# A change to a kernel

A Trainium2 kernel in raw Bass. Each change is traced through the code before it is run; then its result is given, and at the end why.

## The inputs

From the reference program:

~~~python
D_MODEL = 1024
BATCH = 1
SEQ = 256
DEPTH = 1
D_MIX = D_MODEL
D_S5 = D_MIX // 2
S5_GROUP = 16
N_S5_GROUPS = D_S5 // S5_GROUP
S5_STATE = 64
D_GDN = D_MIX - D_S5
GDN_HEAD_DIM = 128
N_GDN_HEADS = D_GDN // GDN_HEAD_DIM
CONV_WIDTH = 4
CHUNK = 64
D_IN = D_S5 + 4 * D_GDN + 2 * N_GDN_HEADS
N_EXPERT_GROUPS = 4
EXPERTS_PER_GROUP = 8
N_EXPERTS = N_EXPERT_GROUPS * EXPERTS_PER_GROUP
TOP_K_IN_GROUP = 2
D_EXPERT = D_MODEL // 4
N_MOD = 6
EPS = 1e-6
DEPTH_2 = 4
N_MIXERS = 3
N_A = (DEPTH_2 + 2) // 3
N_B = (DEPTH_2 + 1) // 3
N_C = DEPTH_2 // 3
D_FF = 2816
NEG_INF = -1e30
HEADS_A = 16
HEAD_DIM_A = D_MODEL // HEADS_A
LEFT_CHUNKS = 8
BAND = (LEFT_CHUNKS + 1) * CHUNK
REL_CLIP = 128
GMLP_CHUNK = 128
D_GATE = D_MODEL
GMLP_GROUPS = 8
GMLP_GROUP_DIM = D_GATE // GMLP_GROUPS
HEADS_C = 8
HEAD_DIM_C = D_MODEL // (2 * HEADS_C)
Q_BLOCK = 128
_drawn_inputs = setup_inputs
def setup_inputs(seed=0):
    out = dict(first_inputs(seed))
    for name, value in second_inputs(seed + 1).items():
        if name != "x":
            out[name + "_2"] = value
    return out
def setup_inputs(seed=0):
    import zlib
    import numpy as np
    out = dict(_drawn_inputs(seed))
    spreads = {}
    factors = {'norm1_g': 3.311,
     'lam_re': 64.0,
     's5_b_re': 4.045,
     's5_b_im': 2.887,
     's5_c_re': 3.217,
     's5_c_im': 3.653,
     'b_glu': 41.285,
     'gdn_norm_g': 3.7,
     'b_ln_g_2': 3.595,
     'b_ln_b_2': 3.162,
     'c_lambda_2': 2.888,
     'norm2_g': 5.974}
    for name, (base, spread) in spreads.items():
        noise = np.random.default_rng([zlib.crc32(name.encode()), seed]).standard_normal(out[name].shape)
        drawn = base * np.exp(spread * noise) if base else spread * noise
        out[name] = jnp.asarray(drawn.astype(out[name].dtype))
    for name, factor in factors.items():
        out[name] = (out[name] * factor).astype(out[name].dtype)
    return out
~~~

## The kernel

This version passes the check below. Parts that the changes do not touch are left out, as marked.

~~~python
import math
from contextlib import ExitStack
import numpy as np
import concourse.bass as bass
from concourse import mybir
F32 = mybir.dt.float32
F32R = mybir.dt.float32r
ALU = mybir.AluOpType
ACT = mybir.ActivationFunctionType
AX = mybir.AxisListType.X
P = 128
D = 1024
T = 256
KD = D // P
NT = T // P
# ... lines 16 to 22 left out
LAYERS = 4
KINDS = [i % 3 for i in range(LAYERS)]
# ... lines 25 to 62 left out
class Plan:
# ... lines 64 to 66 left out
    def add(self, name, *counts):
# ... lines 68 to 79 left out
def build(nc, a, out):
    ctx = ExitStack()
    sems = {}
    def S(name):
        if name not in sems:
            sems[name] = ctx.enter_context(nc.semaphore(name))
        return sems[name]
    def sb(name, shape, dt=F32):
        return ctx.enter_context(nc.sbuf_tensor(name, shape, dt))
    with ctx:
# ... lines 90 to 92 left out
        x = sb("x", [P, NT, D])
        act_f = sb("act_f", [P, KD, T])
        act_hi = sb("act_hi", [P, KD, T], F32R)
        act_lo = sb("act_lo", [P, KD, T], F32R)
# ... lines 97 to 113 left out
        psum = ctx.enter_context(nc.psum_tensor("psum", [P, 8, 512], F32))
# ... lines 115 to 118 left out
        def col(name, k=0, n=1):
            at = COLS[name][0] + k
            return cols[:, at:at + n]
# ... lines 122 to 136 left out
        def split_hi(act, s, n):
# ... lines 138 to 140 left out
            act.activation(whi[s][:], raw[s][:], ACT.Copy).then_inc(hi_ready[s], 1)
# ... lines 142 to 150 left out
        def proj_t(pe, s, bank, act_k=KD, m0=0, ms=2, k_cols=256, act0=None):
            hi, lo = slab_views(s, 2048 // k_cols)
            for m in range(ms):
                for k in range(act_k):
                    if act0 is not None and m == 0 and k % 2 == 0:
                        pe.wait_ge(S("act_lo"), act0 + 2 + k // 2 + 1)
                    c = (m0 + m) * P
# ... lines 158 to 169 stand in the diff
                    last.then_inc(first_done, 1)
            return last
        ss_pre, ss_post = small[:, 0:2 * NT], small[:, 16:16 + 2 * NT]
        r_pre, r_post = small[:, 8:8 + NT], small[:, 24:24 + NT]
        HALF = D // 2
        def pre_act(act, n):
            for t in range(NT):
                for h in range(2):
# ... lines 178 to 193 left out
                    act.activation(junk[:, h * HALF:(h + 1) * HALF], x[:, t, h * HALF:(h + 1) * HALF], ACT.Square,
                                   scale=D ** -0.5, accum_out=ss_pre[:, 2 * t + h:2 * t + h + 1]).then_inc(S("pre_sums"), 1)
# ... lines 196 to 201 left out
        def rstd(pool, out_ap, in_ap, scale, eps, sem):
            power(pool, out_ap, pool.tensor_scalar(out_ap, in_ap, scale, eps, ALU.mult, ALU.add), sem)
        def rstd_of_halves(pool, out_ap, means, eps, sem):
            power(pool, out_ap, pool.tensor_scalar(out_ap, means[:, 0:1], means[:, 1:2], eps, ALU.add, ALU.add), sem)
# ... lines 206 to 211 left out
        PIECES = ((0, 0, 4, 4), (0, 4, 4, 5), (1, 0, 2, 6), (1, 2, 2, 7), (1, 4, 2, 0), (1, 6, 2, 1))
        N_PIECES = len(PIECES)
        gain_row = act_f[:, 0:4, :].rearrange("p k t -> p (k t)")
        def gain_load(pool, n, sem, count):
            pool.wait_ge(S(sem), count)
            pool.dma_start(gain_row, a["gains"][n - 2:n - 1, :].to_broadcast([P, D])).then_inc(S("gain_loaded"), 16)
        def act_before(n_act):
            first = [0, N_PIECES, N_PIECES + 4]
            if n_act < 3:
                return first[n_act]
            l, i = divmod(n_act - 3, 4)
            return 2 * N_PIECES + 4 + l * (3 * N_PIECES + 4) + (0, N_PIECES, 2 * N_PIECES, 2 * N_PIECES + 4)[i]
        def pre_pe(pe, n):
            for t, k0, nk, bank in PIECES:
                pe.wait_ge(S("normed"), 2 * NT * n + 2 * t + k0 // 4 + 1)
                for c in range(nk):
                    k = k0 + c
                    last = pe.transpose(psum[:, bank, c * P:(c + 1) * P], normed_rows(n, t)[:, k * P:(k + 1) * P], ident)
# ... lines 230 to 233 left out
        def pre_rows_dve(dve, n, between=None):
            for t in range(NT):
# ... lines 236 to 238 left out
                for h in range(2):
                    hs = slice(h * HALF, (h + 1) * HALF)
# ... lines 241 to 247 left out
        def pre_dve(dve, n, n_act):
            for q, piece in enumerate(PIECES):
                dve.wait_ge(S("act_hi"), act_before(n_act) + q + 1)
                _, _, nk, bank = piece
                whole = act_piece(act_f, piece) if n < 2 else th_view(psum[:, bank, 0:nk * P])
                dve.tensor_tensor(act_piece(act_lo, piece), whole, act_piece(act_hi, piece).bitcast(F32), ALU.subtract)\
                   .then_inc(S("act_lo"), 1)
        def pre_hi_act(act, n, n_act):
            for q, piece in enumerate(PIECES):
                act.wait_ge(S("transposed"), N_PIECES * n + q + 1)
                _, _, nk, bank = piece
                act.activation(act_piece(act_hi, piece), th_view(psum[:, bank, 0:nk * P]), ACT.Copy).then_inc(S("act_hi"), 1)
        def pre_mod_act(act, n, n_act, n_f, scales, shifts):
            def modulated(q):
                act.wait_ge(S("transposed"), N_PIECES * n + q + 1)
                t, k0, nk, bank = PIECES[q]
                for c in range(nk):
                    k = k0 + c
                    last = act.activation(act_f[:, k, t * P:(t + 1) * P], psum[:, bank, c * P:(c + 1) * P], ACT.Identity,
                                          bias=shifts(k), scale=scales(k))
                last.then_inc(S("act_f"), nk // 2)
            f_count = 8 * n_f
            modulated(0)
            for q, piece in enumerate(PIECES):
# ... lines 272 to 274 left out
                act.wait_ge(S("act_f"), f_count)
                act.activation(act_piece(act_hi, piece), act_piece(act_f, piece), ACT.Copy).then_inc(S("act_hi"), 1)
        def split_dve(dve, n_act):
            for q in range(4):
                dve.wait_ge(S("act_hi"), act_before(n_act) + q + 1)
                dve.tensor_tensor(act_lo[:, 2 * q:2 * q + 2, :], act_f[:, 2 * q:2 * q + 2, :],
                                  act_hi[:, 2 * q:2 * q + 2, :].bitcast(F32), ALU.subtract).then_inc(S("act_lo"), 1)
        def split_act(act, n_act, n_f):
            for q in range(4):
                act.wait_ge(S("act_f"), 8 * n_f + 2 * q + 2)
# ... lines 285 to 292 left out
            def done(ins):
                ins.then_inc(S(name), 1)
                count[0] += 1
                eng.wait_ge(S(name), count[0])
# ... lines 297 to 301 left out
        def rep(ap, m):
            return ap.unsqueeze(1).to_broadcast([P, m, ap.shape[1]])
        def y_before(n):
            return 5 + 8 * (n // 3) + (0, 3, 5)[n % 3]
        def y_wait(eng, n, t, h):
            l, part = divmod(n, 3)
            if part == 1:
                if t:
                    eng.wait_ge(slab_used[1], PLAN.base[f"wo{l}"][1] + h + 1)
# ... lines 311 to 316 left out
        def post_act(act, n, f):
            for t in range(NT):
                for h in range(2):
# ... lines 320 to 326 left out
                    act.activation(junk[:, h * HALF:(h + 1) * HALF], acc[:, 2 * t + h, :], ACT.Square, scale=D ** -0.5 / f,
                                   accum_out=ss_post[:, 2 * t + h:2 * t + h + 1]).then_inc(S("post_sums"), 1)
# ... lines 329 to 368 left out
        def h_hi_step(act, b, hb, i):
            act.wait_ge(S("h_raw"), i + (hb + 1))
            act.wait_ge(slab_used[GD], i + b[GD])
            act.activation(h_hi[:].rearrange("p m t -> p (m t)"), h_raw, ACT.Copy).then_inc(S("h_hi"), 1)
        def ff_act(act, name, n, hb, nxt, gates=None):
# ... lines 374 to 386 left out
            act.activation(tail_hi, raw[GD][:], ACT.Copy).then_inc(hi_ready[GD], 1)
            act.wait_ge(S("h_raw"), hb + n)
            act.activation(tail_h_hi[:].rearrange("p m t -> p (m t)"), h_raw, ACT.Copy).then_inc(S("h_hi"), 1)
            head_act(act, nxt, 1)
        def gate_diag(dve, w):
            dve.tensor_tensor(diag[:], rep(ident, NT), w.to_broadcast([P, NT, P]), ALU.mult).then_inc(S("gate_diag"), 1)
        def h_step(dve, b, hb, i, gates):
# ... lines 394 to 397 left out
            else:
# ... lines 399 to 402 left out
                dve.tensor_tensor(v, v, rep(gates, 2), ALU.mult).then_inc(S("h_raw"), 1)
# ... lines 404 to 409 left out
        def ff_dve(dve, name, n, hb, nxt, gates=None):
# ... lines 411 to 427 left out
            head_dve(dve, nxt, 1)
        def ff_up(pe, b, hb, i, gate, act0=None):
# ... lines 430 to 433 left out
            proj_t(pe, GA, g, act0=act0).then_inc(slab_used[GA], 1)
# ... lines 435 to 438 left out
        def ff_down(pe, b, hb, i, first, last):
# ... lines 440 to 446 left out
            for t in range(NT):
                ts = slice(t * P, (t + 1) * P)
                for n in range(2):
                    ns = slice(n * 512, (n + 1) * 512)
# ... lines 451 to 456 left out
        def ff_pe(pe, name, n, hb, n_act, gate=None):
            b = PLAN.base[name]
            ff_up(pe, b, hb, 0, gate, act_before(n_act))
# ... lines 460 to 467 left out
        def head_act(act, name, *which):
            for j in which or range(2):
                if name:
                    split_hi(act, *slab_at(name, j))
        def head_dve(dve, name, *which):
            for j in which or range(2):
                if name:
                    split_lo(dve, *slab_at(name, j))
# ... lines 476 to 486 left out
            eng.wait_ge(slab_used[s], n + 1)
        def cols_pe(pe, name, n0, n1, kind, evac0, act0=None):
            def one(i, s, act0=None):
                pe.wait_ge(lo_ready[s], i + (PLAN.base[name][s] + 1))
                pe.wait_ge(S("proj_evac"), i * 2 + (evac0 + s - 1))
# ... lines 492 to 498 stand in the diff
                one(first, 0, act0)
                one(first, 1)
                first += 1
            with pe.Fori(first, n1 // 2) as i:
                one(i, 0)
                one(i, 1)
        def wo_pe(pe, name, n_act):
            for j in range(4):
                s, n = slab_at(name, j)
                pe.wait_ge(lo_ready[s], n + 1)
                proj_n(pe, s, lambda t: acc[:, 2 * t + j // 2, (j % 2) * T:(j % 2 + 1) * T], S("y_ready") if j % 2 else None,
                       None if j else act_before(n_act))\
                    .then_inc(slab_used[s], 1)
        def wo_act(act, name, nxt):
# ... lines 513 to 515 left out
            head_act(act, nxt, 0)
        def wo_dve(dve, name, nxt, first):
            for j in range(4):
                next_lo(dve, name, j, 4)
            if first:
                head_dve(dve, nxt, 0)
# ... lines 522 to 534 left out
        N_ADA, ADA_FIRST = 6 * D // 256, 2 * D // 256
        mod = arena[:, 0:6 * D]
        ada_tiles = [raw[0][:], raw[1][:], raw[2][:], act_f[:].rearrange("p k t -> p (k t)"), scratch[:, 2048:4096],
# ... lines 538 to 555 left out
        def ada_pe(pe, j):
            b, uses = ada_place(j)
            pe.wait_ge(S(f"ada_loaded{b}"), 16 * uses)
            if 2 <= j < ADA_FIRST:
                pe.wait_ge(S("proj_evac"), j - 1)
# ... lines 561 to 566 left out
        def ada_dve(dve, done, j):
            dve.wait_ge(S("ada_used"), j + 1)
            sem = S("proj_evac" if j < ADA_FIRST else "ada_evac")
            part, c = divmod(j, D // 256)
            if part in (2, 5):
                dve.wait_ge(S("bias_loaded"), 32)
                row = mod[:, j * 256:(j + 1) * 256]
                dve.tensor_tensor(row, row, ada_bank(j), ALU.add).then_inc(sem, 1)
            else:
                dve.tensor_tensor(diag[:], ada_bank(j).rearrange("p (k n) -> p k n", k=2), rep(ident, 2), ALU.mult).then_inc(sem, 1)
# ... lines 577 to 589 left out
        def s5_param_act(act):
            act.wait_ge(S("cols_loaded"), 16)
            act.activation(c_act, col("c", 0, KD), ACT.Silu).then_inc(S("c_act"), 1)
            act.activation(step_s, col("log_step", 0, 16), ACT.Exp).then_inc(S("s5_step"), 1)
# ... lines 594 to 598 left out
        def s5_param_dve(dve, done):
# ... lines 600 to 604 left out
            dve.tensor_tensor(lr_s, col("lam_re", 0, 16), step_s, ALU.mult).then_inc(S("s5_lr"), 1)
# ... lines 606 to 613 left out
            dve.tensor_scalar(k_s, k_s, -1.0, math.pi / 2, ALU.mult, ALU.add).then_inc(S("s5_angle"), 1)
# ... lines 615 to 686 left out
        def w_in_act(act):
            for j in range(10):
                s = j % 2
                cols_used(act, "w_in", j)
                bank = psum[:, 4 + s, :].rearrange("p (m t) -> p m t", m=2)
                if j < 2:
                    act.activation(u[:, 2 * j:2 * j + 2, :], bank, ACT.Copy).then_inc(S("proj_evac"), 1)
                elif j < 8:
# ... lines 695 to 697 left out
                    act.activation(pads[s][:, :, CONV - 1:], bank, ACT.Copy).then_inc(S("proj_evac"), 1)
                else:
                    act.activation(zs[:, 2 * (j - 8):2 * (j - 8) + 2, :], bank, ACT.Silu).then_inc(S("proj_evac"), 1)
                next_hi(act, "w_in", j, 10)
            split_hi(act, GD, PLAN.base["w_glu"][GD])
        def w_in_dve(dve, done):
# ... lines 704 to 706 left out
            for j in range(10):
                if 2 <= j < 8:
                    jj = j - 2
                    dve.wait_ge(S("proj_evac"), ADA_FIRST + j + 1)
# ... lines 711 to 726 left out
        def s5_pe(pe):
            b_re, b_im = (junk[:, i * 512:(i + 1) * 512].rearrange("p (c s) -> p c s", c=CS5) for i in range(2))
            pe.wait_ge(S("s5_b_loaded"), 16)
            def bu(g):
                if g >= 2:
                    pe.wait_ge(S("s5_turned"), g - 1)
                for m in range(2):
                    j = 2 * g + m
                    r, c = 32 * (j % 4), j // 4
                    bank = psum[:, 2 * (g % 2) + m, :]
# ... lines 737 to 739 left out
            pe.wait_ge(S("proj_evac"), ADA_FIRST + 10)
# ... lines 741 to 764 left out
        def s5_dve(dve, done):
# ... lines 766 to 791 left out
            for c in range(CS5):
                y = psum[:, 4 + c % 2, (c // 2) * T:(c // 2 + 1) * T]
                dve.scalar_tensor_tensor(act_f[:, c, :], u[:, c, :], col("s5_d", c), y, ALU.mult, ALU.add).then_inc(S("s5_yd"), 1)
# ... lines 795 to 800 left out
            for m in range(CS5):
                dve.wait_ge(S("glu_gate"), m + 1)
                dve.tensor_tensor(act_f[:, m, :], act_f[:, m, :], sg[:, m, :], ALU.mult).then_inc(S("act_f"), 1)
            ada_dve(dve, done, ADA_FIRST + 9)
        def s5_act(act):
            for q in range(2):
                act.wait_ge(S("s5_yd"), 2 * q + 2)
                act.activation(act_f[:, 2 * q:2 * q + 2, :], act_f[:, 2 * q:2 * q + 2, :], ACT.Gelu_apprx_tanh).then_inc(S("glu_f"), 1)
                act.wait_ge(S("glu_f"), q + 1)
                act.activation(act_hi[:, 2 * q:2 * q + 2, :], act_f[:, 2 * q:2 * q + 2, :], ACT.Copy).then_inc(S("glu_hi"), 1)
# ... lines 811 to 825 left out
        def rows_of(pe, bank, diag_ap, diag_sem, before, sem):
# ... lines 827 to 937 left out
        def gdn_act(act):
# ... lines 939 to 941 left out
            for i in range(2):
                act.wait_ge(S("qkv"), i + 1)
                act.activation(sq[:, i * 1024:(i + 1) * 1024], blk(3 + i), ACT.Square).then_inc(S("qk_sq"), 1)
            act.wait_ge(S("gate_in"), 1)
            act.activation(e_s, e_s, ACT.Exp, scale=-1.0).then_inc(S("gate_exp"), 1)
            act.activation(bg_s, bg_s, ACT.Exp, scale=-1.0).then_inc(S("gate_exp"), 1)
            act.activation(ea_s, col("a_log", 0, TH), ACT.Exp).then_inc(S("gate_exp"), 1)
            act.wait_ge(S("gate_exp"), 1)
            act.activation(e_s, e_s, ACT.Ln, bias=one_col).then_inc(S("gate_ln"), 1)
            act.wait_ge(S("head_sums"), 1)
            act.activation(qk_r, psum[:, 0, 0:16], ACT.Sqrt, bias=eps_col).then_inc(S("head_root"), 1)
# ... lines 953 to 962 left out
            act.activation(nkc, psum[:, 0, :], ACT.Copy, scale=-1.0).then_inc(S("kc_read"), 1)
            act.wait_ge(S("v_new"), 1)
            act.activation(vn0, psum[:, 1, :], ACT.Copy).then_inc(S("vn_read"), 1)
            act.wait_ge(S("state"), 1)
            act.activation(s1, psum[:, 6, :], ACT.Copy).then_inc(S("state_read"), 1)
            act.wait_ge(S("v_new"), 2)
            act.activation(vn1, psum[:, 7, :], ACT.Copy).then_inc(S("vn_read"), 1)
            act.wait_ge(S("gdn_o"), 1)
            act.activation(o_sq, banks(2), ACT.Square).then_inc(S("gdn_sq"), 1)
            act.activation(o_f, banks(2), ACT.Copy).then_inc(S("gdn_of"), 1)
            act.wait_ge(S("head_sums"), 2)
            act.activation(o_r, psum[:, 4, 0:TH], ACT.Sqrt, bias=eps_col, scale=1.0 / DK).then_inc(S("head_root"), 1)
        def gdn_dve(dve, done):
# ... lines 976 to 1032 left out
            dve.tensor_copy(th_view(mt_inv), rep(ident, TH)).then_inc(S("inv_start"), 1)
# ... lines 1034 to 1053 left out
            for h in range(HEADS):
                dve.scalar_tensor_tensor(act_f[:, CS5 + h, :], tok_view(o_f)[:, h, :], col("gdn_g"), zs[:, h, :], ALU.mult, ALU.mult)\
                   .then_inc(S("act_f"), 1)
        def router_pe(pe):
            pe.wait_ge(S("act_f"), 8 * 3)
# ... lines 1059 to 1077 left out
        def router_dve(dve, done):
# ... lines 1079 to 1091 left out
            for t in range(NT):
                ex = lg[:, t, 4:36].rearrange("p (g e) -> p e g", g=N_GROUPS)
                done(dve.tensor_tensor(sel4[:, t, :, :], ex, rep(by(geq, 4)[:, t, :], PER_GROUP), ALU.mult))
            done(dve.reduce_sum(by(sel, 8), sel4, AX))
            best(sel, PER_GROUP, m1, oh1, first[:])
            done(dve.scalar_tensor_tensor(sel, oh1, -3.0e38, sel, ALU.mult, ALU.add))
# ... lines 1098 to 1100 left out
            done(dve.reduce_sum(gden, by(gexp, 4), AX))
            done(dve.reciprocal(gden, gden))
            dve.wait_ge(S("pair_exp"), 1)
            done(dve.tensor_scalar(w1, pair_e, 1.0, None, ALU.add))
# ... lines 1105 to 1109 left out
            done(dve.tensor_tensor(oh1, oh1, oh2, ALU.add))
            for t in range(NT):
                dst = comb[:, t, :].rearrange("p (g e) -> p g e", g=N_GROUPS)
                last = dve.tensor_tensor(dst, bc(by(geq, 4)[:, t, :], PER_GROUP), rep(by(oh1, 8)[:, t, :], N_GROUPS), ALU.mult)
            done(last)
            gate_diag(dve, comb[:, :, 0:1])
        def residual_dve(dve, done, s, used, part, final):
            gate = mod[:, part * D:(part + 1) * D].rearrange("p (b n) -> p b n", b=2)
            for t in range(NT):
# ... lines 1119 to 1123 left out
                dve.tensor_tensor(x[:, t, :], x[:, t, :], xn(t), ALU.add).then_inc(S("moe_x" if final else "x_ready"), 1)
        def final_act(act):
            for t in range(NT):
# ... lines 1127 to 1129 left out
                act.activation(junk, x[:, t, :], ACT.Square, accum_out=f_sum[:, t:t + 1]).then_inc(S("final_sums"), 1)
        def final_pool(pool):
            for t in range(NT):
                pool.wait_ge(S("final_sums"), t + 1)
                rstd(pool, f_rstd[:, t:t + 1], f_sum[:, t:t + 1], 1.0 / D, EPS, S("final_rstd"))
# ... lines 1135 to 1140 left out
        ATT = [l for l in range(LAYERS) if KINDS[l] != 1]
        SC = T + P
        q_a = arena[:, 0:2048].rearrange("p (c t) -> p c t", t=T)
        k_a = arena[:, 2048:4096].rearrange("p (c t) -> p c t", t=T)
        v_a = arena[:, 4096:6144].rearrange("p (t n) -> p t n", t=NT)
# ... lines 1146 to 1150 left out
        TURNS = 8
        lam_p, lam_e, nlam, subg = tiny(2), tiny(2), tiny(1), tiny(1)
        o2, sub_diag = arena[:, 14336:16384], arena[:, 0:2048]
        sub_r = tiny(16)
        def same_before(l):
            return KINDS[:l].count(KINDS[l])
# ... lines 1157 to 1163 stand in the diff
            return 3 + 4 * l + which
        def f_index(l):
            return 3 + l
        def qkv_act(act, l):
            name = f"mix{l}"
            for j in range(12):
# ... lines 1170 to 1180 stand in the diff
            for j in range(n_proj(l)):
                next_lo(dve, name, j, n_proj(l))
        def bias_pool(pool, l):
            n = ATT.index(l)
            pool.wait_ge(S("pre_rstd"), NT * (4 + 3 * l))
            for b in range(4):
# ... lines 1187 to 1190 left out
                if KINDS[l] == 2:
# ... lines 1192 to 1195 left out
                    pool.dma_start(bias_a[s], bass.AP(tensor=tab.tensor, offset=base, ap=[[1, P], [512, 4], [1, T]]))\
                        .then_inc(S(f"bias_in{s}"), 16)
                    pool.wait_ge(S(f"bias_in{s}"), 16 * (bt // 2 + 1))
                    pool.memset(bias_a[s][64:P, :, 192:256], -1e30).then_inc(S("bias_ready"), 1)
            if KINDS[l] == 0:
                pool.wait_ge(S("bias_ready"), 4 * same_before(l) + 4)
# ... lines 1202 to 1208 stand in the diff
                    b = 4 * n + g // 2
                    if KINDS[l] == 0:
                        pe.wait_ge(S("bias_ready"), 4 * same_before(l) + g // 2 + 1)
                    else:
                        pe.wait_ge(S(f"bias_in{b % 2}"), 16 * (b // 2 + 1))
                if gt >= 2:
                    pe.wait_ge(S("exp"), 4 * (gt - 1))
                for hh in range(2):
                    h = 2 * g + hh
                    rs, c, bank = slice((h % 2) * 64, (h % 2 + 1) * 64), h // 2, 2 * (g % 2) + hh
                    bias = bias_a[(4 * n + g // 2) % 2][:, 2 * (g % 2) + hh, :]
                    pe.matmul(psum[:, bank, 0:T], turn, bias, start=True, stop=False)
                    pe.matmul(psum[:, bank, 0:T], q_a[rs, c, P:T], k_a[rs, c, :], start=False, stop=True)
                    pe.matmul(psum[:, bank, T:SC], turn, bias[:, P:T], start=True, stop=False)
                    last = pe.matmul(psum[:, bank, T:SC], q_a[rs, c, 0:P], k_a[rs, c, 0:P], start=False, stop=True)
# ... lines 1224 to 1233 left out
            def out_of(g):
                pe.wait_ge(S("pt"), TURNS * n + g + 1)
                if g >= 2:
                    if KINDS[l] == 0:
                        pe.wait_ge(S("act_f"), 8 * f_index(l) + g - 1)
                    else:
                        pe.wait_ge(S("att_read"), TURNS * same_before(l) + g - 1)
                for hh in range(2):
                    p0, p1 = pt_a[:, hh * SC:hh * SC + T], pt_a[:, hh * SC + T:(hh + 1) * SC]
                    if KINDS[l] == 0:
                        h = 2 * g + hh
                        dst, vs = psum[hh * 64:(hh + 1) * 64, 6 + g % 2, 0:T], slice(h * 64, (h + 1) * 64)
                    else:
                        dst, vs = psum[:, 6 + g % 2, 0:T], slice(g * P, (g + 1) * P)
                    alone = KINDS[l] == 0
                    pe.matmul(dst, v_a[:, 0, vs], p0, start=alone or hh == 0, stop=False)
                    last = pe.matmul(dst[:, P:T], v_a[:, 1, vs], p1, start=False, stop=alone or hh == 1)
                last.then_inc(S("att_o"), 1)
# ... lines 1252 to 1261 stand in the diff
                    out_of(g - 1)
                turned(g)
            out_of(TURNS - 1)
            if KINDS[l] == 2:
                pe.wait_ge(S("att_read"), TURNS * (same_before(l) + 1))
# ... lines 1267 to 1269 left out
        def att_act(act, l):
            n = ATT.index(l)
            if KINDS[l] == 2:
                act.wait_ge(S("lam_sum"), 1)
                act.activation(lam_e, psum[:, 7, 0:2], ACT.Exp).then_inc(S("lam_exp"), 1)
            def exps(g):
# ... lines 1276 to 1279 left out
                for i, ks in enumerate((slice(0, T), slice(T, SC))):
                    for hh in range(2):
                        e = 2 * i + hh
                        act.activation(prob_a[gt % 2][:, hh, ks], psum[:, 2 * (g % 2) + hh, ks], ACT.Exp, bias=mx_a[gt % 2][:, e:e + 1],
                                       accum_out=sum_a[gt % 2][:, e:e + 1]).then_inc(S("exp"), 1)
            def read_out(g):
                act.wait_ge(S("att_o"), TURNS * n + g + 1)
                o = psum[:, 6 + g % 2, 0:T]
                if KINDS[l] == 0:
                    act.activation(act_f[:, g, :], o, ACT.Copy).then_inc(S("act_f"), 1)
                else:
                    act.activation(act_f[:, g, :], o, ACT.Copy)
                    act.activation(o2[:, g * T:(g + 1) * T], o, ACT.Square).then_inc(S("att_read"), 1)
            exps(0)
            exps(1)
            for g in range(TURNS):
                if g in (0, 2):
                    head_act(act, f"wo{l}", g // 2)
                act.wait_ge(S("pt_raw"), TURNS * n + g + 1)
                act.wait_ge(S("att_o"), TURNS * n + g)
                act.activation(pt_a, banks(4, 2)[:, 0:2 * SC], ACT.Copy).then_inc(S("pt"), 1)
# ... lines 1301 to 1305 left out
            if KINDS[l] == 2:
                act.wait_ge(S("head_sums"), same_before(l) + 3)
                act.activation(sub_r, psum[:, 0, 0:16], ACT.Sqrt, bias=eps_col, scale=1.0 / P).then_inc(S("head_root"), 1)
        def att_dve(dve, l, done):
            n = ATT.index(l)
            if KINDS[l] == 2:
                lam = col("lam_c", 0, 4).rearrange("p (a b) -> p a b", b=2)
                dve.tensor_tensor(lam_p, lam[:, :, 0], lam[:, :, 1], ALU.mult).then_inc(S("lam_prod"), 1)
                done(dve.tensor_scalar(subg, col("subln"), 1.0 - LAMBDA_INIT, None, ALU.mult))
                dve.wait_ge(S("lam_exp"), 1)
                done(dve.tensor_tensor(nlam, lam_e[:, 1:2], lam_e[:, 0:1], ALU.subtract))
                done(dve.tensor_scalar(nlam, nlam, LAMBDA_INIT, None, ALU.subtract))
            def maxes(g):
# ... lines 1319 to 1321 left out
                dve.reduce_max(mx[:, 0:2], psum[:, b0:b0 + 2, 0:T], AX)
                done(dve.reduce_max(mx[:, 2:4], psum[:, b0:b0 + 2, T:SC], AX))
                dve.tensor_scalar(mx, mx, -1.0, None, ALU.mult).then_inc(S("nmax"), 1)
            def normalise(g):
# ... lines 1326 to 1329 left out
                if KINDS[l] == 2:
# ... lines 1331 to 1336 left out
            for g in range(TURNS):
                normalise(g)
                if g in (1, 3):
                    head_dve(dve, f"wo{l}", g // 2)
                if g + 2 < TURNS:
                    maxes(g + 2)
            if KINDS[l] == 2:
# ... lines 1344 to 1347 left out
                for h in range(8):
                    dve.scalar_tensor_tensor(act_f[:, h, :], act_f[:, h, :], subg, psum[:, h // 2, (h % 2) * T:(h % 2 + 1) * T], ALU.mult, ALU.mult)\
                       .then_inc(S("act_f"), 1)
        GROUPS = 8
        u_b, v_b = tok_view(arena[:, 0:2048]), arena[:, 2048:4096].rearrange("p (t n) -> p t n", t=NT)
        ws_t, ws_in = th_view(blk(4)), th_view(blk(5))
        w_sum, bs_b, vc_sq = blk(6), blk(8), blk(9)
        v_part = tiny(NT * 4)
        v_mean, v_var, v_rstd = tiny(NT), tiny(NT), tiny(NT)
        def gmlp_loads(pool):
            pool.dma_start(ws_in, a["b_w_s"].rearrange("g t s -> t g s")).then_inc(S("ws_in"), 16)
            pool.dma_start(bs_b, a["b_b_s"].to_broadcast([P, D])).then_inc(S("b_rows"), 16)
# ... lines 1360 to 1369 left out
        def gmlp_pe(pe):
            pe.wait_ge(S("w_part"), GROUPS)
            for t in range(NT):
                pe.wait_ge(S("v_normed"), t + 1)
                for g in range(GROUPS):
                    last = pe.matmul(psum[:, 2 * t + g // 4, (g % 4) * P:(g % 4 + 1) * P], v_b[:, t, g * P:(g + 1) * P], ws_t[:, g, :],
                                     start=True, stop=True)
                    if g % 4 == 3:
                        last.then_inc(S("spatial"), 1)
        def gmlp_act(act, l):
            name = f"mix{l}"
            for j in range(8):
# ... lines 1382 to 1400 stand in the diff
        def gmlp_dve(dve, l, done):
            name = f"mix{l}"
            for j in range(n_proj(l)):
                next_lo(dve, name, j, n_proj(l))
                if j == 0:
                    dve.wait_ge(S("ws_turned"), 1)
                    dve.tensor_tensor(ws_t, th_view(banks(2)), rep(mat("upto"), GROUPS), ALU.mult).then_inc(S("ws_t"), 1)
                if j == 3:
                    dve.wait_ge(S("w_sums"), 1)
                    dve.wait_ge(S("b_rows"), 16)
                    for g in range(GROUPS):
# ... lines 1412 to 1432 stand in the diff
            if r == 2:
                pool.wait_ge(S("x_ready"), 2 * NT)
            elif r > 2:
                pool.wait_ge(S("x_half"), 2 * NT * (r - 2))
            pool.dma_start(rows[:, r % 2, :], a["rows"][r:r + 1, :].to_broadcast([P, D])).then_inc(S(f"row_loaded{r % 2}"), 16)
        @block.sync
        def _(sp):
# ... lines 1440 to 1469 left out
            def layer_ff(l, half_ff):
                wi, wo = a[f"{half_ff}_w_in"], a[f"{half_ff}_w_out"]
                return ff_src(wi, l, 0), ff_src(wi, l, D_FF), ff_row(wo, l)
            def mixer_src(l):
                w = a["b_w_in" if KINDS[l] == 1 else f"{'abc'[KINDS[l]]}_w_qkv"]
# ... lines 1475 to 1478 left out
            for l in range(LAYERS):
                ff_load(sp, f"ff{l}a", FF_STEPS, *layer_ff(l, "ff1"), lambda: cols_load(sp, f"mix{l}", mixer_src(l), 0, 1))
                cols_load(sp, f"mix{l}", mixer_src(l), *range(2, n_proj(l)))
                cols_load(sp, f"wo{l}", lambda j: col_slab(a[f"{'abc'[KINDS[l]]}_w_o"][l // 3], 256 * j), *range(4))
# ... lines 1483 to 1490 left out
        def _(pool):
# ... lines 1492 to 1501 left out
            gain_load(pool, 2, "act_lo", act_before(3))
# ... lines 1503 to 1526 left out
        def _(act):
# ... lines 1528 to 1530 left out
            for part in (2, 5):
                gate = slice(part * D, (part + 1) * D)
                act.dma_start(mod[:, gate], a["b_ada"][:, gate].to_broadcast([P, D])).then_inc(S("bias_loaded"), 16)
# ... lines 1534 to 1547 left out
            head_act(act, "moe", 1)
# ... lines 1549 to 1552 left out
            for l in range(LAYERS):
                pre_act(act, 2 + 3 * l)
                pre_hi_act(act, 2 + 3 * l, act_index(l, 0))
                ff_act(act, f"ff{l}a", FF_STEPS, ff_hb(l, 0), f"mix{l}")
                post_act(act, 3 * l, 0.5)
                pre_act(act, 3 + 3 * l)
                pre_hi_act(act, 3 + 3 * l, act_index(l, 1))
                if KINDS[l] == 1:
# ... lines 1561 to 1564 left out
                split_act(act, act_index(l, 2), f_index(l))
                wo_act(act, f"wo{l}", f"ff{l}b")
                post_act(act, 3 * l + 1, 1.0)
                pre_act(act, 4 + 3 * l)
                pre_hi_act(act, 4 + 3 * l, act_index(l, 3))
                head_act(act, f"ff{l}b", 1)
# ... lines 1571 to 1573 left out
        def _(dve):
# ... lines 1575 to 1582 left out
            head_dve(dve, "w_in", 0)
            pre_dve(dve, 0, 0)
            head_dve(dve, "w_in", 1)
# ... lines 1586 to 1594 left out
            head_dve(dve, "moe", 1)
# ... lines 1596 to 1599 left out
            for l in range(LAYERS):
                pre_rows_dve(dve, 2 + 3 * l)
                pre_dve(dve, 2 + 3 * l, act_index(l, 0))
                ff_dve(dve, f"ff{l}a", FF_STEPS, ff_hb(l, 0), f"mix{l}")
                post_dve(dve, 3 * l, 3 * l + 1)
                pre_rows_dve(dve, 3 + 3 * l)
                pre_dve(dve, 3 + 3 * l, act_index(l, 1))
                if KINDS[l] == 1:
                    gmlp_dve(dve, l, done)
                else:
# ... lines 1610 to 1615 stand in the diff
                pre_dve(dve, 4 + 3 * l, act_index(l, 3))
                head_dve(dve, f"ff{l}b", 1)
                ff_dve(dve, f"ff{l}b", FF_STEPS, ff_hb(l, 1), f"ff{l + 1}a" if l < LAYERS - 1 else None)
                post_dve(dve, 3 * l + 2, 3 * l + 3)
        @block.tensor
        def _(pe):
# ... lines 1622 to 1628 left out
            gdn_pe(pe)
            wo_pe(pe, "w_out", 1)
            pre_pe(pe, 1)
            router_pe(pe)
            ff_pe(pe, "moe", N_EXPERTS, 0, 2, gate_row)
            for l in range(LAYERS):
# ... lines 1635 to 1650 stand in the diff
                ff_pe(pe, f"ff{l}b", FF_STEPS, ff_hb(l, 1), act_index(l, 3))
def kernel(**inputs):
    import concourse.bacc as bacc
    from concourse.bass_utils import run_bass_kernel_spmd
    v = {k: np.asarray(a) for k, a in inputs.items()}
    def chunks(row):
# ... lines 1657 to 1675 left out
    parts = {
# ... lines 1677 to 1684 left out
        "ln_g": chunks(v["b_ln_g_2"][0]), "ln_b": chunks(v["b_ln_b_2"][0]),
# ... lines 1686 to 1692 left out
    gains = v["norm_g_2"][:, [0, 2, 4], :].reshape(-1, D)
    rows = np.concatenate([v["normf_g"][None], v["norm_g_2"][:, [1, 3, 5], :].reshape(-1, D)], 0)
# ... lines 1695 to 1711 left out
    result = nc.dram_tensor("result", (T, D), F32, kind="ExternalOutput").ap()
    build(nc, args, result)
    r = run_bass_kernel_spmd(nc, [feeds], core_ids=[0])
    return r.results[0]["result"].reshape(1, T, D)
~~~

## The check

Each version is built for the chip and then run in the instruction-level simulator with its race detector on. The run must end, and the outputs must be finite and agree with the reference within bounds. A version can fail by a data race, a semaphore race, a deadlock, NaN or inf, wrong values, a read of memory that it has not written, or a refusal by the build. The simulator fills memory that was never written with NaN and refuses most reads of bytes that still belong to an earlier tile. The race detector takes semaphore waits and drains, with what follows from them, as order. Queue order serves between TensorE's matmuls and transposes, except in the row-tile case below; on another engine it does not order a compute instruction's write after an earlier compute instruction's read, whatever the distance. It also counts as data races, when nothing orders them, two engines on one PSUM bank and 32-partition quadrant, reads included; two matmuls from different row tiles of one tiling mode into one bank and quadrant; and two Pool instructions in which different Q7 cores both read or both write the same 16 partitions, the cores being counted from each operand's start partition. A wait on an engine's compute instruction covers its earlier compute instructions. Most reads of SBUF or PSUM bytes last written under another tensor's name are refused, padding included.

## Change 1, to the kernel above

~~~diff
--- before.py
+++ after.py
@@ -158,12 +158,16 @@
                     last = three(pe, psum[:, bank, m * T:(m + 1) * T], (hi[:, k, c:c + P], lo[:, k, c:c + P]),
                                  (act_hi[:, k, :], act_lo[:, k, :]), k == 0, k == act_k - 1)
             return last
-        def proj_n(pe, s, out_of, first_done=None, act0=None):
+        def quarter_of(t, k):
+            return 0 if t or k % 2 else k // 2 + 1
+        def piece_of(t, k):
+            return sum((p[0], p[1]) <= (t, k) for p in PIECES) if (t, k) in [(p[0], p[1]) for p in PIECES] else 0
+        def proj_n(pe, s, out_of, first_done=None, act0=None, part_of=quarter_of):
             hi, lo = slab_views(s, KD)
             for t in range(NT):
                 for k in range(KD):
-                    if act0 is not None and t == 0 and k % 2 == 0:
-                        pe.wait_ge(S("act_lo"), act0 + k // 2 + 1)
+                    if act0 is not None and part_of(t, k):
+                        pe.wait_ge(S("act_lo"), act0 + part_of(t, k))
                     last = three(pe, out_of(t), (act_hi[:, k, t * P:(t + 1) * P], act_lo[:, k, t * P:(t + 1) * P]),
                                  (hi[:, k, :], lo[:, k, :]), k == 0, k == KD - 1)
                 if first_done and t == 0:
@@ -492,7 +496,7 @@
                 if kind == "t":
                     last = proj_t(pe, s, 4 + s, act0=act0)
                 else:
-                    last = proj_n(pe, s, lambda t: psum[:, 4 + s, t * T:(t + 1) * T])
+                    last = proj_n(pe, s, lambda t: psum[:, 4 + s, t * T:(t + 1) * T], act0=act0, part_of=piece_of)
                 last.then_inc(slab_used[s], 1)
             first = n0 // 2
             if act0 is not None:
@@ -1157,7 +1161,7 @@
         def n_proj(l):
             return 8 if KINDS[l] == 1 else 12
         def order(l, j):
-            return j
+            return (j - 4) % n_proj(l)
         def proj_base(l):
             return ADA_FIRST + 10 + sum(n_proj(i) for i in range(l))
         def act_index(l, which):
@@ -1170,11 +1174,11 @@
                 cols_used(act, name, j)
                 bank = psum[:, 4 + j % 2, :].rearrange("p (m t) -> p m t", m=2)
                 if j < 4:
-                    act.activation(q_a[:, 2 * j:2 * j + 2, :], bank, ACT.Copy, scale=0.125).then_inc(S("proj_evac"), 1)
+                    act.activation(v_a[:, :, j * 256:(j + 1) * 256], bank, ACT.Copy).then_inc(S("proj_evac"), 1)
                 elif j < 8:
-                    act.activation(k_a[:, 2 * j - 8:2 * j - 6, :], bank, ACT.Copy).then_inc(S("proj_evac"), 1)
+                    act.activation(q_a[:, 2 * j - 8:2 * j - 6, :], bank, ACT.Copy, scale=0.125).then_inc(S("proj_evac"), 1)
                 else:
-                    act.activation(v_a[:, :, (j - 8) * 256:(j - 7) * 256], bank, ACT.Copy).then_inc(S("proj_evac"), 1)
+                    act.activation(k_a[:, 2 * j - 16:2 * j - 14, :], bank, ACT.Copy).then_inc(S("proj_evac"), 1)
                 next_hi(act, name, j, 12)
         def cols_dve(dve, l):
             name = f"mix{l}"
@@ -1202,7 +1206,6 @@
         def att_pe(pe, l):
             n = ATT.index(l)
             turn = mat("ident") if KINDS[l] == 2 else mat("flip")
-            pe.wait_ge(S("proj_evac"), proj_base(l) + 12)
             def scores(g):
                 gt = TURNS * n + g
                 if g % 2 == 0:
@@ -1252,10 +1255,13 @@
             if KINDS[l] == 2:
                 pe.wait_ge(S("lam_prod"), 1)
                 pe.matmul(psum[:, 7, 0:2], mat("ones"), lam_p, start=True, stop=True).then_inc(S("lam_sum"), 1)
-                pe.wait_ge(S("lam_exp"), 1)
+            pe.wait_ge(S("proj_evac"), proj_base(l) + 9)
             scores(0)
             scores(1)
+            cols_pe(pe, f"mix{l}", 10, 12, "t", proj_base(l))
             for g in range(TURNS):
+                if g == 0:
+                    pe.wait_ge(S("proj_evac"), proj_base(l) + 12)
                 if g + 2 < TURNS:
                     scores(g + 2)
                 if g:
@@ -1382,19 +1388,21 @@
                 cols_used(act, name, j)
                 bank = psum[:, 4 + j % 2, :].rearrange("p (m t) -> p m t", m=2)
                 if j < 4:
-                    act.activation(u_b[:, 2 * j:2 * j + 2, :], bank, ACT.Gelu).then_inc(S("proj_evac"), 1)
+                    act.activation(v_b[:, 0, j * 256:(j + 1) * 256], bank[:, 0, :], ACT.Gelu, accum_out=v_part[:, j:j + 1])
+                    act.activation(v_b[:, 1, j * 256:(j + 1) * 256], bank[:, 1, :], ACT.Gelu, accum_out=v_part[:, 4 + j:5 + j])\
+                       .then_inc(S("proj_evac"), 1)
                 else:
-                    i = j - 4
-                    act.activation(v_b[:, 0, i * 256:(i + 1) * 256], bank[:, 0, :], ACT.Gelu, accum_out=v_part[:, i:i + 1])
-                    act.activation(v_b[:, 1, i * 256:(i + 1) * 256], bank[:, 1, :], ACT.Gelu, accum_out=v_part[:, 4 + i:5 + i])\
-                       .then_inc(S("proj_evac"), 1)
+                    act.activation(u_b[:, 2 * j - 8:2 * j - 6, :], bank, ACT.Gelu).then_inc(S("proj_evac"), 1)
                 next_hi(act, name, j, 8)
-            for t in range(NT):
-                act.wait_ge(S("v_mean"), 1)
-                if t:
-                    act.wait_ge(S("v_sq"), t)
-                act.activation(vc_sq, v_b[:, t, :], ACT.Square, bias=v_mean[:, t:t + 1], accum_out=v_var[:, t:t + 1]).then_inc(S("v_sq"), 1)
-            head_act(act, f"wo{l}")
+                if j == 3:
+                    for t in range(NT):
+                        act.wait_ge(S("v_mean"), 1)
+                        if t:
+                            act.wait_ge(S("v_sq"), t)
+                        act.activation(vc_sq, v_b[:, t, :], ACT.Square, bias=v_mean[:, t:t + 1], accum_out=v_var[:, t:t + 1])\
+                           .then_inc(S("v_sq"), 1)
+                if j in (6, 7):
+                    head_act(act, f"wo{l}", j - 6)
         def gmlp_pool(pool):
             pool.wait_ge(S("v_sq"), NT)
             rstd(pool, v_rstd, v_var, 1.0 / D, EPS, S("v_rstd"))
@@ -1412,21 +1420,27 @@
                         gs = slice(g * P, (g + 1) * P)
                         dve.scalar_tensor_tensor(w_sum[:, gs], banks(0)[:, gs], col("ln_b", g), bs_b[:, gs], ALU.mult, ALU.add)\
                            .then_inc(S("w_part"), 1)
-            dve.wait_ge(S("proj_evac"), proj_base(l) + 8)
-            done(dve.reduce_sum(v_mean, v_part.rearrange("p (t i) -> p t i", t=NT), AX))
-            dve.tensor_scalar(v_mean, v_mean, -1.0 / D, None, ALU.mult).then_inc(S("v_mean"), 1)
-            dve.wait_ge(S("v_rstd"), 1)
-            for t in range(NT):
-                dve.tensor_scalar(v_b[:, t, :], v_b[:, t, :], v_mean[:, t:t + 1], v_rstd[:, t:t + 1], ALU.add, ALU.mult)\
-                   .then_inc(S("v_normed"), 1)
+                    dve.wait_ge(S("proj_evac"), proj_base(l) + 4)
+                    done(dve.reduce_sum(v_mean, v_part.rearrange("p (t i) -> p t i", t=NT), AX))
+                    dve.tensor_scalar(v_mean, v_mean, -1.0 / D, None, ALU.mult).then_inc(S("v_mean"), 1)
+                if j == 4:
+                    dve.wait_ge(S("v_rstd"), 1)
+                    for t in range(NT):
+                        dve.tensor_scalar(v_b[:, t, :], v_b[:, t, :], v_mean[:, t:t + 1], v_rstd[:, t:t + 1], ALU.add, ALU.mult)\
+                           .then_inc(S("v_normed"), 1)
             dve.wait_ge(S("w_part"), GROUPS)
-            head_dve(dve, f"wo{l}")
             dve.wait_ge(S("spatial"), 2 * NT)
             for g in range(GROUPS):
                 sv = psum[:, 0:4, (g % 4) * P:(g % 4 + 1) * P].rearrange("p (t b) n -> p t b n", t=NT)[:, :, g // 4, :]
                 y = act_f[:, g, :].rearrange("p (t n) -> p t n", t=NT)
-                done(dve.scalar_tensor_tensor(y, sv, col("ln_g", g), rep(w_sum[:, g * P:(g + 1) * P], NT), ALU.mult, ALU.add))
-                dve.tensor_tensor(act_f[:, g, :], act_f[:, g, :], u_b[:, g, :], ALU.mult).then_inc(S("act_f"), 1)
+                last = dve.scalar_tensor_tensor(y, sv, col("ln_g", g), rep(w_sum[:, g * P:(g + 1) * P], NT), ALU.mult, ALU.add)
+            done(last)
+            for i in range(4):
+                if i == 3:
+                    head_dve(dve, f"wo{l}", 0)
+                dve.wait_ge(S("proj_evac"), proj_base(l) + 5 + i)
+                pair = slice(2 * i, 2 * i + 2)
+                dve.tensor_tensor(act_f[:, pair, :], act_f[:, pair, :], u_b[:, pair, :], ALU.mult).then_inc(S("act_f"), 2)
         def ff_hb(l, which):
             return N_EXPERTS + (2 * l + which) * FF_STEPS
         def row_load(pool, r):
@@ -1610,6 +1624,8 @@
                     cols_dve(dve, l)
                     att_dve(dve, l, done)
                 split_dve(dve, act_index(l, 2))
+                if KINDS[l] == 1:
+                    head_dve(dve, f"wo{l}", 1)
                 wo_dve(dve, f"wo{l}", f"ff{l}b", False)
                 post_dve(dve, 3 * l + 1, 3 * l + 2)
                 pre_rows_dve(dve, 4 + 3 * l, lambda: head_dve(dve, f"ff{l}b", 0))
@@ -1635,16 +1651,16 @@
                 pre_pe(pe, 2 + 3 * l)
                 ff_pe(pe, f"ff{l}a", FF_STEPS, ff_hb(l, 0), act_index(l, 0))
                 pre_pe(pe, 3 + 3 * l)
-                nt = 4 if KINDS[l] == 1 else 8
                 if KINDS[l] == 1:
                     gmlp_turn_pe(pe)
-                cols_pe(pe, f"mix{l}", 0, nt, "t", proj_base(l), act_before(act_index(l, 1)))
+                cols_pe(pe, f"mix{l}", 0, 4, "n", proj_base(l), act_before(act_index(l, 1)))
                 if KINDS[l] == 1:
                     gmlp_sums_pe(pe)
-                cols_pe(pe, f"mix{l}", nt, nt + 4, "n", proj_base(l))
-                if KINDS[l] == 1:
+                    cols_pe(pe, f"mix{l}", 4, 6, "t", proj_base(l))
                     gmlp_pe(pe)
+                    cols_pe(pe, f"mix{l}", 6, 8, "t", proj_base(l))
                 else:
+                    cols_pe(pe, f"mix{l}", 4, 10, "t", proj_base(l))
                     att_pe(pe, l)
                 wo_pe(pe, f"wo{l}", act_index(l, 2))
                 pre_pe(pe, 4 + 3 * l)
~~~

### Trace

1. The hunks in the diff's order.
 - `proj_n`: gains `part_of`, with `quarter_of` as default and `piece_of` new. It touches waits on `act_lo`.
 - `cols_pe`: the "n" branch takes `act0` and `piece_of` (banks 4, 5).
 - `order`: slabs rotate by 4.
 - `qkv_act`: evacuates v, then q, then k into `v_a`, `q_a`, `k_a`.
 - `att_pe`: the wait for 12 evacuations and the `lam_exp` wait go. There is a wait for 9 before `scores(0)`, slabs 10 and 11 follow `scores(1)`, then a wait for 12 at g=0.
 - `gmlp_act`: v first, squares at j=3, wo heads at j=6, 7.
 - `gmlp_dve`: mean at j=3, normalise at j=4, the tail in pairs with `act_f` +2, wo head 0 at i=3.
 - DVE main: wo head 1 after `split_dve`.
 - PE main: new slab order.

2. `quarter_of(0,k)` for k=0,2,4,6 gives 1,2,3,4, and 0 for odd k or t=1. These are the removed waits, `act0 + k // 2 + 1`, so `wo_pe` is unchanged.

3. `piece_of`: the starts (0,0),(0,4),(1,0),(1,2),(1,4),(1,6) give 1..6, and other pairs give 0. At t=0, k=0 the PE needs `act_hi/act_lo[:, 0:4, 0:128]`, which is piece 0; t=1, k=6 needs piece 5. Each operand is therefore waited for before its first use. All six are covered by the end of slab 0, so slabs 1.. need no `act0`.

4. Does slab 0 now write bank 4 too early? The old wait was for `act_lo` at `act0+3`; the new one is for `act0+1`. Bank 4 holds piece 0 only. `pre_hi_act` reads it before `act_hi`, and `pre_dve` reads it in the instruction that raises `act_lo` to `act0+1`. Pieces 1..5 lie in banks 5, 6, 7, 0, 1. Slab 1 uses bank 5, after all six pieces. The two t halves of bank 4 are sequential groups, so the second `first_mm` clears bits and not finished data, as the Trainium skill's PSUM page says. No conflict.

5. Rotation: for 12 slabs, j=0..3 gives 8..11 (v), j=4..7 gives 0..3 (q), j=8..11 gives 4..7 (k). For 8 slabs, j=0..3 gives 4..7 (v) and j=4..7 gives 0..3 (u). The evacuation indices agree: q at j=4 is 2j-8=0 and at j=7 is 6; k at j=8 is 0 and at j=11 is 6. PE kinds agree: 0..3 "n", 4..11 "t". The caller of `order`, presumably in `mixer_src`, is left out.

6. Attention, first trips. `proj_evac >= base+9` means j=0..8 are evacuated: all of v and q, and k chunks 0 and 1. `scores(g)` reads chunk `c = h // 2 = g`, so g=0, 1 need chunks 0 and 1, which are written. `scores(2)` follows the g==0 wait for `base+12`. The ACT writes for j=9..11 go to chunks 2..7, disjoint from what PE reads.
 Banks: `scores` uses 0..3 and slabs 10, 11 use 4, 5. Slab 10 waits `i*2 + (evac0+s-1)` = base+9, so j=8 has left bank 4; slab 11 waits base+10, so j=9 has left bank 5. `att_act` reads P from banks 4, 5, and `turned(0)` comes after the wait for 12, so j=10 and 11 have left too.

7. Do the early scores deadlock with ACT, which needs slabs 10 and 11 before `att_act`? `scores(0)` and `scores(1)` wait for bias and, at gt=8, `exp >= 28`, at gt=9, `exp >= 32`: both from the previous attention layer. For n=0 there is no `exp` wait. The bias comes from Pool, which for b=0 starts at `pre_rstd`; the remaining lines of its wait are left out, and the diff does not move them. No cycle shows.

8. Layer 2: PE waits `lam_prod` before issuing slabs 10 and 11, and DVE raises it after `cols_dve`. Does `cols_dve` need slab 10 used? Its last real split is slab 11 by `next_lo(…, 9, 12)`, which needs slab 9 used, and slab 9 is in `cols_pe(4, 10)`. Trips j=10 and 11 have no slab j+2. The body of `next_lo` is left out; its count argument `n_proj(l)` fits a guard, and no printed line shows another wait. ACT reaches `lam_sum` after j=11, which needs the lo parts of slabs 10 and 11, already made by then. DVE waits `lam_exp` only after raising `lam_prod`. The chain ends.

9. The removed `lam_exp` wait: ACT reads bank 7 for it, and PE next writes bank 7 in `out_of(1)`. That waits `pt >= 8n+2`, raised by ACT later than the Exp in its queue; a wait on an engine's compute instruction covers its earlier compute instructions. `out_of(0)` writes bank 6. Closed.

10. gMLP, v chain. ACT j=0..3 writes `v_b` and `v_part` columns j and 4+j. DVE at j=3 makes slab 5's lo part, runs `w_part`, waits `base+4` and makes `v_mean`. ACT at j=3 runs `next_hi` first, so slab 5's hi exists before ACT waits for `v_mean`. `w_sums` comes from PE after slabs 0..3. Meanwhile PE can run slabs 4 and 5, whose splits precede the waits. Pool waits `v_sq` 2, DVE at j=4 waits `v_rstd`. `next_lo` at j=4 needs slab 4 used, and PE issues slabs 4 and 5 before `gmlp_pe`. No cycle.
 Reads: the Squares follow `v_mean`, which follows the evacuations; in-place normalisation follows `v_rstd`, hence both Squares; the second Square waits `v_sq` 1 before rewriting `vc_sq`.

11. `gmlp_pe` between slabs 5 and 6: it waits `w_part` 8, so DVE has left banks 0, 1 and, earlier in its queue, banks 2, 3. `v_normed` 1 and 2 cover `v_b`. It writes banks 0..3; slabs 6 and 7 use banks 4 and 5, so the DVE tail's reads meet no PE write in a shared bank. Slab 7's lo comes from DVE j=5, before the `spatial` wait.

12. Tail: eight `scalar_tensor_tensor` writes to `act_f`, then `done(last)` covers all eight. Pair i waits `base+5+i`: i=0 is j=4 (chunks 0, 1) and i=3 is j=7 (chunks 6, 7). Shapes are [P,2,T] on both sides in SBUF. Increments 4×2=8 match `split_act`'s `8*n_f + 2*q + 2`; an increment of `nk // 2` = 2 is already used.
 Does `split_act` overwrite `act_hi` under slab 7? ACT has passed `cols_used` for j=7, so PE has finished reading; `act_lo` follows `act_hi`.

13. Wo heads: ACT splits wo 0 after slab 6 is used and wo 1 after slab 7. `j-6` gives `which=(0,)`, a non-empty tuple, so only that slab is split. DVE makes wo 0's lo at i=3, after `base+7`, with ACT's hi needing nothing from that pair. It makes wo 1's after `split_dve`, while `split_act` needs only `act_f`. Slabs stay in order per slot, and `wo_pe` slab 1 merely waits. `wo_pe` writes `acc` after `act_lo`, which follows every `sv` read.

14. Forecast: no fault found. The riskiest new access is slab 0's write to bank 4 after one piece, closed by `act0 + part_of(t, k)` with bank 4 holding piece 0 alone. The `lam_prod` wait ahead of slab 10 comes next, closed as far as printed lines go. What remains is the unseen bodies of `next_lo` and `mixer_src`. The version should pass.

Verdict before the run: it passes the check (chance of passing: 83 in 100).

### Result

The version passed the check.

## Why change 1 passed

A near version deadlocked:

~~~text
DeadlockException: Deadlock detected!
simulate(): machine quiescent with 11 timeline(s) still parked — deadlock:
  Core 0: ACT waits for PE, PE waits for ACT.
  The program has branches, so an instruction said to be still to come may never run.
  Core 0: ACT is stuck at I-2436 (Activation, kernel.py:1181): slab_used0 (Sem109) is 113 and must be >= 114. PE I-10873 (Matmult, kernel.py:150) would add 1, but comes 68 instructions after I-10800, where PE is stuck; 17 more instructions would add to it.
[cut]
~~~

From that version to this one:

~~~diff
--- before.py
+++ after.py
@@ -1256,5 +1256,4 @@
                 pe.wait_ge(S("lam_prod"), 1)
                 pe.matmul(psum[:, 7, 0:2], mat("ones"), lam_p, start=True, stop=True).then_inc(S("lam_sum"), 1)
-                pe.wait_ge(S("lam_exp"), 1)
             pe.wait_ge(S("proj_evac"), proj_base(l) + 9)
             scores(0)
~~~

The ordering could most easily have broken around `lam_exp` in the differential-attention layer. PE now issues slabs 10 and 11 inside `att_pe`, through `cols_pe(pe, f"mix{l}", 10, 12, "t", proj_base(l))`. ACT raises `lam_exp` in `att_act`, after `qkv_act` has evacuated all twelve slabs. PE must therefore issue slab 10 without waiting for `lam_exp`.

The near version differs only by keeping `pe.wait_ge(S("lam_exp"), 1)` ahead of that call. Its message shows ACT at an Activation needing `slab_used0` at 114 while it is 113; the PE Matmult that would add 1 lies 68 instructions beyond PE's stop. The PE wait is cut from the message. It is `lam_exp`, the only line that differs; line 1181 is the k evacuation, and of its even slabs only j=10 is issued inside `att_pe`. The rule comes from the code: a wait may not precede the instructions that its own producer needs. Before the change all slabs preceded `att_pe`, so the wait was harmless.

Dropping it leaves bank 7 ordered. `out_of(1)`, its next PE writer here, waits `pe.wait_ge(S("pt"), TURNS * n + g + 1)`. ACT raises that count after the `lam_e` Exp, and a wait on an engine's compute instruction covers its earlier compute instructions. The near run tests the cycle, not bank 7's order; the passing simulation reported no race there. No chip run is shown.

The trace in hindsight. The forecast was right. Step 8 decided it: "ACT reaches `lam_sum` after j=11" and "DVE waits `lam_exp` only after raising `lam_prod`", so slabs 10 and 11 need nothing from `lam_exp`. Step 9 showed that the removed wait was not needed for bank 7. Step 8 leaned on the left-out body of `next_lo`, step 5 on the left-out caller of `order`, and step 7 on left-out `bias_pool` lines. The pass settles these for the simulated run. Step 14 ranked slab 0's bank 4 write as riskiest and did not name the `lam_exp` cycle, although step 8 had closed the chain it would break.

To carry over. When projection slabs move behind a wait already in a consumer routine, check whether that wait's producer must first evacuate those slabs; when the wait is removed, find the later wait that orders the bank it guarded.
